# A change to a kernel

A Trainium2 kernel in Tile. Each change is traced through the code before it is run; then its result is given, and at the end why.

## The inputs

From the reference program:

~~~python
D_MODEL = 1024
BATCH = 1
SEQ = 256
DEPTH = 1
DEC_BATCH = 1
DEC_SEQ = 2048
PAST_LEN = 512
GRID_W = 64
EXPAND = 2
D_MIX = EXPAND * D_MODEL
D_SSD = D_MIX // 2
D_CONF = D_MIX - D_SSD
SSD_HEAD_DIM = 64
SSD_HEADS = D_SSD // SSD_HEAD_DIM
SSD_GROUPS = 2
HEADS_PER_GROUP = SSD_HEADS // SSD_GROUPS
D_STATE = 128
SSD_CONV_W = 5
SSD_CONV_CH = D_SSD + 2 * SSD_GROUPS * D_STATE
CHUNK = 128
N_DIR = 2
CONF_CONV_W = 31
EPS = 1e-6
I_Z = D_SSD
I_XBC = I_Z + SSD_CONV_CH
I_DT = I_XBC + N_DIR * SSD_HEADS
I_GA = I_DT + D_CONF
I_GB = I_GA + D_CONF
IN_COLS = I_GB + D_CONF
kernel_name = "hybrid_ssd_conformer_diffusion_step"
_drawn_inputs = setup_inputs
def setup_inputs(seed: int = 0) -> dict:
    key = jax.random.key(seed)
    ks = jax.random.split(key, 24)
    f32 = jnp.float32
    nrm = lambda k, shape, s: jax.random.normal(k, shape, f32) * s
    dt0 = jnp.exp(jax.random.uniform(ks[12], (DEPTH, N_DIR, SSD_HEADS), f32,
                                     np.log(1e-3).astype(np.float32), np.log(1e-1).astype(np.float32)))
    return {
        "x_prompt": nrm(ks[0], (BATCH, SEQ, D_MODEL), 1.0),
        "x_sample": nrm(ks[1], (DEC_BATCH, DEC_SEQ, D_MODEL), 1.0),
        "state_ssd": nrm(ks[2], (DEC_BATCH, DEPTH, N_DIR, SSD_HEADS, SSD_HEAD_DIM, D_STATE), 0.1),
        "c": nrm(ks[3], (DEC_BATCH, D_MODEL), 1.0),
        "c_ctx": nrm(ks[4], (D_MODEL,), 1.0),
        "w_mod": nrm(ks[5], (DEPTH, D_MODEL, 3 * D_MODEL), 0.2 * D_MODEL ** -0.5),
        "b_mod": nrm(ks[6], (DEPTH, 3 * D_MODEL), 0.02),
        "g_pre": 1.0 + nrm(ks[7], (DEPTH, D_MODEL), 0.1),
        "g_post": 1.0 + nrm(ks[8], (DEPTH, D_MODEL), 0.1),
        "w_in": nrm(ks[9], (DEPTH, D_MODEL, IN_COLS), D_MODEL ** -0.5),
        "ssd_conv_w": nrm(ks[10], (DEPTH, SSD_CONV_W, SSD_CONV_CH), SSD_CONV_W ** -0.5),
        "ssd_conv_b": nrm(ks[11], (DEPTH, SSD_CONV_CH), 0.01),
        "ssd_a_log": jnp.log(jax.random.uniform(ks[13], (DEPTH, N_DIR, SSD_HEADS), f32, 1.0, 16.0)),
        "ssd_dt_bias": dt0 + jnp.log(-jnp.expm1(-dt0)),
        "ssd_d": 1.0 + nrm(ks[14], (DEPTH, SSD_HEADS), 0.1),
        "ssd_norm_g": 1.0 + nrm(ks[15], (DEPTH, D_SSD), 0.1),
        "conf_conv_w": nrm(ks[16], (DEPTH, CONF_CONV_W, D_CONF), CONF_CONV_W ** -0.5),
        "conf_conv_b": nrm(ks[17], (DEPTH, D_CONF), 0.01),
        "conf_ln_g": 1.0 + nrm(ks[18], (DEPTH, D_CONF), 0.1),
        "conf_ln_b": nrm(ks[19], (DEPTH, D_CONF), 0.01),
        "w_out": nrm(ks[20], (DEPTH, D_MIX, D_MODEL), D_MIX ** -0.5),
    }
def setup_inputs(seed=0):
    import zlib
    import numpy as np
    out = dict(_drawn_inputs(seed))
    spreads = {}
    factors = {'state_ssd': 8.0,
     'g_post': 5.111,
     'ssd_conv_b': 3.146,
     'ssd_d': 7.882,
     'ssd_norm_g': 5.106,
     'conf_conv_b': 8.0,
     'conf_ln_g': 8.0,
     'conf_ln_b': 64.0}
    for name, (base, spread) in spreads.items():
        noise = np.random.default_rng([zlib.crc32(name.encode()), seed]).standard_normal(out[name].shape)
        drawn = base * np.exp(spread * noise) if base else spread * noise
        out[name] = __import__('jax').numpy.asarray(drawn.astype(out[name].dtype))
    for name, factor in factors.items():
        out[name] = (out[name] * factor).astype(out[name].dtype)
    return out
~~~

## The kernel

This version passes the check below. Parts that the changes do not touch are left out, as marked.

~~~python
from contextlib import ExitStack
import concourse.bass as bass
import concourse.tile as tile
from concourse import mybir
from concourse.masks import make_identity
from concourse._compat import with_exitstack
F32 = mybir.dt.float32
F32R = mybir.dt.float32r
BF16 = mybir.dt.bfloat16
AF = mybir.ActivationFunctionType
ALU = mybir.AluOpType
MUL, ADD, SUB, MAX, MIN = ALU.mult, ALU.add, ALU.subtract, ALU.max, ALU.min
PSUM = bass.MemoryType.PSUM
DRAM = bass.MemoryType.DRAM
P = 128
D = 1024
KT = D // P
NH = 16
HD = 64
NT = 18
# ... lines 21 to 36 stand in the diff
NCOL = 392
NEG = -1.0e30
LN_FLOOR = 2.0611536181902037e-09
def merge(a, na, b, nb):
    steps, x, y = [], 0, 0
    for _ in range(na + nb):
        if y * na >= x * nb and x < na or y >= nb:
            steps.append(a)
            x += 1
        else:
            steps.append(b)
            y += 1
    return steps
def take(gen, n):
    for _ in range(n):
        yield next(gen, None)
@with_exitstack
def backbone_kernel(ctx, tc, xa, xt_in, cols, rows, wconv, conf_b, gp_row, bg_row, state0, w_mod, w_dt, w_in, w_out,
                    y_ctx, y_lat, new_state):
    nc = tc.nc
    V, S, G, T, DMA = nc.vector, nc.scalar, nc.gpsimd, nc.tensor, nc.sync
    const = ctx.enter_context(tc.tile_pool(name="const", bufs=1))
    psp = ctx.enter_context(tc.tile_pool(name="psum", bufs=1, space=PSUM))
    drp = ctx.enter_context(tc.tile_pool(name="dram", bufs=1, space=DRAM))
    def bank(tag, name):
        return psp.tile([P, 512], F32, tag=tag, name=name, bufs=3 if tag == "mm" else 5)
    def dram(name, shape):
# ... lines 64 to 85 stand in the diff
    cv = const.tile([P, NCOL], F32, name="cv")
    DMA.dma_start(cv, cols)
    nhalf = const.tile([P, 1], F32, name="nhalf")
    G.memset(nhalf, -0.5)
    ones = const.tile([P, P], F32, name="ones")
    G.memset(ones, 1.0)
    eTb = const.tile([P, NT, NH], F32, name="eTb")
    S1 = const.tile([P, 2, KT], F32, name="S1")
    SH = const.tile([P, 2, KT], F32, name="SH")
    lnq = const.tile([P, 4, KT], F32, name="lnq")
# ... lines 96 to 100 left out
    bh = lambda t: t.unsqueeze(2).to_broadcast([P, 8, HD])
    def rstd_of(pool, ms, name):
        r = pool.tile([P, 1], F32, tag="rstd", name=name, bufs=4)
# ... lines 104 to 110 stand in the diff
            DMA.dma_start(dst[j * HD:(j + 1) * HD], src.partition_broadcast(HD))
    def state_out(d, Ssrc, pool, tag, bufs):
        for g in range(2):
            ps = bank("ss", f"so{d}{g}")
            for c in range(4):
                T.transpose(ps[:, c * P:(c + 1) * P], Ssrc[g][:, c * P:(c + 1) * P], ident)
            so = pool.tile([P, 512], F32, tag=tag, name=f"son{d}{g}", bufs=bufs)
            S.copy(so, ps)
            DMA.dma_start(new_state[d, g * 8:(g + 1) * 8].rearrange("(c h) p n -> (h p) c n", h=2),
                          so.rearrange("p (c n) -> p c n", n=P))
    def state_in(d, Sdst, st):
        DMA.dma_start(st, state0[d].rearrange("(c h) p n -> (h p) c n", h=2))
        for g in range(2):
            ps = bank("ss", f"si{d}{g}")
            for c in range(4):
                T.transpose(ps[:, c * P:(c + 1) * P], st[:, 4 * g + c, :], ident)
            S.copy(Sdst[g], ps)
# ... lines 128 to 135 stand in the diff
    pa = ph_a.enter_context(tc.tile_pool(name="pa", bufs=1))
# ... lines 137 to 143 stand in the diff
        return cp.tile([P, 1284], F32, tag="c5", name=name, bufs=5)
    rw = pa.tile([P, 64], F32, name="rw")
    dcol = pa.tile([P, 8], F32, name="dcol")
    nega = pa.tile([P, 32], F32, name="nega")
    cwh = pa.tile([P, 72], F32, name="cwh")
    V.tensor_scalar(cwh, cv[:, 0:72], 0.5, None, MUL)
# ... lines 150 to 156 stand in the diff
    Sf = [pa.tile([P, 512], F32, name=f"Sf{g}") for g in range(2)]
    sc = pa.tile([P, 2, 8], F32, name="sc")
    csl = cv[:, C_C:C_C + 16].rearrange("p (a k) -> p a k", k=8)
    S.activation(sc, csl, AF.Tanh, scale=0.5)
    V.tensor_scalar(sc, sc, 0.5, 0.5, MUL, ADD)
# ... lines 162 to 184 stand in the diff
                         start=(k == 0), stop=(k == KT - 1))
            yield
        mc = bank("ss", f"mc{h}")
        mr = slab(f"mr{h}")
        for s in range(4):
            (V.tensor_copy if s % 2 else S.copy)(mr[0:2, s * 256:(s + 1) * 256], mp[32 * s:32 * s + 2, 0:256])
# ... lines 191 to 194 left out
        ks = slice(4 * h, 4 * h + 4)
        bc4 = lambda c: cv[:, c + 4 * h:c + 4 * h + 4].unsqueeze(1).to_broadcast([P, 2, 4])
        V.scalar_tensor_tensor(S1[:, :, ks], m[:, 1], 1.0, bc4(C_BSC), ADD, ADD)
        V.tensor_tensor(S1[:, :, ks], S1[:, :, ks], bc4(C_GPRE), MUL)
# ... lines 199 to 226 stand in the diff
                S.activation(xt, xt, AF.Square, accum_out=ms)
                V.tensor_scalar(ms, ms, 1.0 / D, EPS, MUL, ADD)
# ... lines 229 to 235 stand in the diff
            t = ts.pop(k)
            q = k % 4
            T.matmul(pd[q * 32:(q + 1) * 32, :BN], wdt[:, k, :], t, start=(k < 4), stop=(k >= 4))
# ... lines 239 to 267 stand in the diff
        wl = wp.tile([P, KT, P], F32R, tag="wl", name=f"wl{c0}_{len(wcols)}", bufs=3)
        wh = wp.tile([P, KT, P], F32R, tag="wh", name=f"wh{c0}_{len(wcols)}", bufs=3)
        for u in range(2):
            ks = slice(4 * u, 4 * u + 4)
            wr = wp.tile([P, 4, P], F32, tag="wr", name=f"wr{c0}_{len(wcols)}{u}", bufs=2)
            t = WCOL.index(c0)
            DMA.dma_start(wr.rearrange("p k n -> p (k n)"), w_in[t * P:(t + 1) * P, u * 512:(u + 1) * 512])
            S.copy(wh[:, ks, :], wr)
            G.tensor_tensor(wl[:, ks, :], wr, wh[:, ks, :].bitcast(F32), SUB)
        return wh, wl
    wcols = []
    for half in range(2):
        wcols += [XBC0 + ct * P for ct in range(NCT)]
        for j in range(8):
            wcols += [GB0 + j * P, GA0 + j * P]
        wcols += [Z0 + j * P for j in range(8)] + [GS0 + j * P for j in range(8)]
    wq = []
    def next_w():
        while len(wq) < 3 and wcols:
            wq.append(load_w(wcols.pop(0)))
        return wq.pop(0)
# ... lines 289 to 308 stand in the diff
        S.activation(e, e, AF.Exp, scale=-1.0)
        yield
        V.tensor_scalar(s, e, 2.0, None, ADD)
        V.reciprocal(s, s)
        V.tensor_tensor(s, s, e, MUL)
        V.tensor_tensor(s2, s, s, MUL)
        V.tensor_scalar(q, s2, 1.0 / 15.0, None, MUL)
        for m in (13, 11, 9, 7, 5, 3):
            V.scalar_tensor_tensor(q, q, 1.0 / m, s2, ADD, MUL)
# ... lines 318 to 328 left out
        pc = bank("ss", f"pc{half}")
        pt = bank("ss", f"pt{half}")
        tri = pa.tile([P, 512], F32, tag="sb", name=f"tri{half}", bufs=1)[:, 0:2 * P].rearrange("p (d l) -> p d l", d=2)
        for d in range(2):
            sg = 1 - 2 * d
            G.affine_select(tri[:, d, :], ones, pattern=[[sg, P]], compare_op=ALU.is_ge, fill=0.0, base=0,
# ... lines 335 to 338 left out
        T.matmul(pt[:, 0:n * 32], ones, la, start=True, stop=True)
# ... lines 340 to 343 left out
        V.tensor_copy(tot, pt[:, 0:n * 32].rearrange("p (i h) -> p i h", h=32))
        V.tensor_tensor(ld, ld, lc, SUB)
        V.tensor_tensor(e, ld, tot, ADD)
        S.activation(e, e, AF.Exp)
# ... lines 348 to 355 stand in the diff
            lr = ev(f"lr{half}{a}")
            V.tensor_copy(lr[:w, 0:P], pl[:w, 0:P])
            S.activation(lr[:w, P:2 * P], pl[:w, 0:P], AF.Exp)
            DMA.dma_start(LT[half][a * P:a * P + w, :], lr[:w, 0:P])
            DMA.dma_start(EL[half][a * P:a * P + w, :], lr[:w, P:2 * P])
        yield
    def xbc_unit(half, ct, hb, tails):
        w = next_w()
        raw = slab(f"raw{half}_{ct}")
        if half == 0:
            G.memset(raw[:, 0:2], 0.0)
# ... lines 367 to 382 stand in the diff
        a = slab(f"cva{half}_{ct}")
# ... lines 384 to 390 stand in the diff
        yield
        S.activation(raw[:, :n], a[:, :n], AF.Tanh)
        yield
        V.scalar_tensor_tensor(a[:, :n], raw[:, :n], 1.0, a[:, :n], ADD, MUL)
        DMA.dma_start(XB[half][ct * P:(ct + 1) * P, :], a[:, :n])
        yield
    def xbc_phase(half, first, hb, prep, tails, dtp):
        def tail_step():
            if tails and next(tails[0], 0) == 0:
# ... lines 400 to 406 stand in the diff
                    s += 1
# ... lines 408 to 416 stand in the diff
            next(u, None)
        tail_step()
        m = 0
        for _ in chain(xbc_unit(half, ct, hb, tails) for ct in range(NF, NCT)):
            m += 1
            if m % 5 == 0:
                tail_step()
            if m % 14 == 7:
                next(dtp, None)
        while tails:
            tail_step()
            next(dtp, None)
        for _ in dtp:
            pass
# ... lines 431 to 455 stand in the diff
            wg = big(f"wg{k}")
            DMA.dma_start(wg, w_mod[k * P:(k + 1) * P, 2 * D:3 * D])
            for a in range(2):
                if k == 0:
                    V.tensor_scalar(acc[a][:, :D], wg, sc[:, a, 0:1], None, MUL)
                else:
                    V.scalar_tensor_tensor(acc[a][:, :D], wg, sc[:, a, k:k + 1], acc[a][:, :D], MUL, ADD)
            yield
        br = [slab("bgr0")[0:1, :D], slab("bgr1")[0:1, :D]]
        DMA.dma_start(br[0], bg_row)
        DMA.dma_start(br[1], gp_row)
        for a in range(2):
            for n in range(2):
                ps = bank("ss", f"gp{a}{n}")
                cs = slice(n * 512, (n + 1) * 512)
                T.matmul(ps[0:1, :], ones[:, 0:1], acc[a][:, cs], start=True, stop=True)
                o = big(f"gr{a}{n}")[0:1, :512]
                V.tensor_tensor(o, ps[0:1, :], br[0][:, cs], ADD)
# ... lines 474 to 476 left out
    def ctx_conv(j):
        g = big(f"cg{j}")
        G.memset(g[:, 0:15], 0.0)
        G.memset(g[:, 271:286], 0.0)
# ... lines 481 to 489 left out
        ps = bank("ss", f"cps{j}")
        for t in range(2):
            T.transpose(ps[:, t * P:(t + 1) * P], acc[:, t * P:(t + 1) * P], ident)
        o = g[:, 768:1024]
        S.mul(o, ps[:, :256], 0.5)
# ... lines 495 to 497 left out
    def lat_conv(j, lp, kbuf):
        cbb = lp.tile([P, HD], F32, tag="cbb", name=f"cbb{j}", bufs=2)
        for h in range(2):
            c0 = j * P + h * 64
            DMA.dma_start(cbb[h * 64:(h + 1) * 64], conf_b[c0:c0 + 64].partition_broadcast(64))
# ... lines 503 to 510 left out
        def expand(u):
            kt = kbuf[u % 2]
            for c4 in range(4):
                rs = slice(c4 * 32, (c4 + 1) * 32)
                src = kd[rs].rearrange("p r (h u q) -> u p h q r", h=2, u=4)[u]
                for h in range(2):
                    eng = S.copy if c4 % 2 else V.tensor_copy
# ... lines 518 to 522 left out
        for u in range(4):
            kt = kbuf[u % 2]
            ps = bank("ss", f"cp{j}_{u}")
            for q in range(4):
                for h in range(2):
                    T.matmul(ps[h * 64:(h + 1) * 64, q * P:(q + 1) * P], x[:, h * 16 + u * 4 + q, :], kt[:, h * 4 + q, :],
# ... lines 529 to 532 left out
            V.scalar_tensor_tensor(vt[:, ::-1, u * 16:(u + 1) * 16].rearrange("p r c -> p c r"),
                                   ps.rearrange("p (c r) -> p c r", r=32), 0.5,
                                   cbb[:, u * 16:(u + 1) * 16].unsqueeze(2).to_broadcast([P, 16, 32]), MUL, ADD)
        for h in range(2):
            c0 = j * P + h * 64
# ... lines 538 to 544 stand in the diff
        DMA.dma_start(bc, xb_slice(i, 8, 4))
        el = None
        if i != 0:
            el = pa.tile([P, 8, P], F32, tag="el", name=f"el{i}", bufs=1)
        E = {}
        def load_lb(g, hq):
            for d in range(2):
                lb = pa.tile([P, 4, P], F32, tag=f"lb{d}", name=f"lb{i}{g}{hq}{d}", bufs=4)
                r0 = il * 32 + d * NH + g * 8 + hq * 4
                DMA.dma_start(lb.rearrange("p h l -> p (h l)"),
                              LT[half][r0:r0 + 4, :].rearrange("h l -> (h l)").partition_broadcast(P))
                E[g, hq, d] = lb
        def mask(g, hq):
            if i != 0:
                q = 4 * g + 2 * hq
                for j in range(2):
                    rs = slice(j * HD, (j + 1) * HD)
                    S.activation(el[rs, q:q + 2, :], E[g, hq, 0][rs, j::2, :], AF.Exp)
            for d in range(2):
                sg = 1 - 2 * d
                G.affine_select(E[g, hq, d], E[g, hq, d], pattern=[[0, 4], [sg, P]], compare_op=ALU.is_ge, fill=NEG,
                                base=0, channel_multiplier=-sg)
        def decay(g, hq):
            for d in range(2):
                lb = E[g, hq, d]
                c = d * NH + g * 8 + hq * 4
                for h in range(4):
                    S.activation(lb[:, h, :], lb[:, h, :], AF.Exp, bias=WB[:, i, c + h:c + h + 1])
# ... lines 573 to 576 left out
        xt, px, py, pst, po = {}, {}, {}, {}, {}
        def x_in(g):
            px[g] = bank("ss", f"px{i}{g}")
            for c in range(4):
                T.transpose(px[g][:, c * P:(c + 1) * P], xT[:, 4 * g + c, :], ident)
        def x_out(g):
            xt[g] = pa.tile([P, 512], F32, tag="xt", name=f"xt{i}{g}", bufs=2)
# ... lines 584 to 602 left out
        def off(g):
# ... lines 604 to 632 left out
        def close(g):
            y = yg[g]
            V.tensor_tensor(y, y, py[g].rearrange("p (q l) -> p q l", l=P), ADD)
            if i != 0:
                G.tensor_tensor(y, y, po[g], ADD)
            DMA.dma_start(YP[i][:, g * 512:(g + 1) * 512], y.rearrange("p q l -> p (q l)"))
# ... lines 639 to 700 left out
        close(1)
        yield
        if i == NCTX - 1:
            state_out(0, Sf, pa, "yo", 1)
            state_in(0, Sf, big("sti0").rearrange("p (q n) -> p q n", n=P))
            yield
    def scan(tiles):
        gens = [pass_a(i) for i in tiles]
        live, t = [], 0
        while gens or live:
            if gens and t % 6 == 0:
                live.append(gens.pop(0))
            for g in list(live):
                if next(g, 0) == 0:
                    live.remove(g)
            t += 1
            yield
    def interleave(blocks, side, n):
        done = 0
        total = len(side)
        for a, _ in enumerate(blocks):
            want = min(total, -(-total * (a + 1) // n))
            while done < want:
                next(side[done], None)
                done += 1
        while done < total:
            next(side[done], None)
            done += 1
# ... lines 729 to 731 left out
    def run(gen):
        for _ in gen:
            pass
# ... lines 735 to 743 stand in the diff
    run(modulation(0))
    DMA.dma_start(wdt.rearrange("p k n -> p (k n)"), w_dt)
    for _ in range(4):
        next(prep)
        next(mod)
    next(mod)
    for _ in range(4):
        next(first[0])
        next(first[1])
        next(mod)
    next(prep)
    for _ in range(4):
        next(prep, None)
        next(first[0])
        next(first[1])
    run(prep)
    DMA.dma_start(rw, rows[0:64].partition_broadcast(P))
    for j in range(2):
        DMA.dma_start(dcol[j * HD:(j + 1) * HD],
# ... lines 763 to 776 stand in the diff
                if b > 0:
                    s += 1
                    if s % 2 == 0:
                        next(prep, None)
# ... lines 781 to 791 stand in the diff
    for u in range(2):
# ... lines 793 to 802 stand in the diff
    ph_a.close()
    ph_1 = ExitStack()
    wo1 = ph_1.enter_context(tc.tile_pool(name="wo1", bufs=1))
    p0 = ph_1.enter_context(tc.tile_pool(name="p0", bufs=1))
    WH, WL = {}, {}
    def load_wo(k, pool):
        wl = pool.tile([P, D], F32R, name=f"wol{k}", tag=f"wol{k}")
        wh = pool.tile([P, D], F32R, name=f"woh{k}", tag=f"woh{k}")
        wr = p0.tile([P, D], F32, tag=("yh", "yl")[k % 2], name=f"wst{k}", bufs=2)
        DMA.dma_start(wr, w_out[k * P:(k + 1) * P, :])
        if k < 8:
            g = cv[:, C_NORMG + k:C_NORMG + k + 1]
            S.activation(wh, wr, AF.Copy, scale=g)
            V.scalar_tensor_tensor(wl, wr, g, wh.bitcast(F32), MUL, SUB)
        else:
            S.copy(wh, wr)
            (G if k in (8, 10, 12, 14) else V).tensor_tensor(wl, wr, wh.bitcast(F32), SUB)
        WH[k], WL[k] = wh, wl
# ... lines 821 to 824 left out
    def ssd_pre(i, first):
        ct = p0.tile([P, 2, P], F32, tag="ct", name=f"ct{i}", bufs=1)
        DMA.dma_start(ct, xb_slice(i, 10, 2))
# ... lines 828 to 830 left out
        DMA.dma_start(z, chan_slice(ZS, i))
        if not first:
            el = p1.tile([P, 8, P], F32, tag="el", name=f"elb{i}", bufs=1)
            decay_rows(el, i, 1)
        for g in range(2):
            gs = slice(4 * g, 4 * g + 4)
            st = p1.tile([P, 512], F32, tag="st", name=f"stl{i}{g}", bufs=1)
            DMA.dma_start(st, ST[i][:, g * 512:(g + 1) * 512])
            if not first:
                po = bank("ss", f"qo{i}{g}")
                for q in range(4):
                    T.matmul(po[:, q * P:(q + 1) * P], Sb[g][:, q * P:(q + 1) * P], ct[:, g, :], start=True, stop=True)
                V.tensor_tensor(el[:, gs, :], el[:, gs, :], y8(po), MUL)
                V.tensor_tensor(y[:, gs, :], y[:, gs, :], el[:, gs, :], ADD)
                G.tensor_tensor(b3(Sb[g]), b3(Sb[g]), bh(eTb[:, i, g * 8:(g + 1) * 8]), MUL)
                G.tensor_tensor(Sb[g], Sb[g], st, ADD)
# ... lines 847 to 850 left out
        G.tensor_tensor(z[:, 0:4, :], z[:, 0:4, :], z[:, 4:8, :], ADD)
        G.tensor_tensor(z[:, 0:2, :], z[:, 0:2, :], z[:, 2:4, :], ADD)
        G.tensor_tensor(z[:, 0, :], z[:, 0, :], z[:, 1, :], ADD)
        return y, z
    def ssd_norm(i, yz):
        y, z = yz
        pm = bank("ss", f"pm{i}")
        T.matmul(pm[:, 0:1], z[:, 0, :], ones[:, 0:1], start=True, stop=True)
        ms = p1.tile([P, 1], F32, tag="ms", name=f"yms{i}", bufs=2)
        V.tensor_scalar(ms, pm[:, 0:1], 1.0 / D, 4.0 * EPS, MUL, ADD)
        r = rstd_of(p1, ms, f"yr{i}")
        return y, r, pm
    def ssd_scale(i, yrp):
        y, r, pm = yrp
        T.matmul(pm[:, P:2 * P], r.to_broadcast([P, P]), ident, start=True, stop=True)
        V.tensor_tensor(y, y, pm[:, P:2 * P].unsqueeze(1).to_broadcast([P, 8, P]), MUL)
        return ssd_hl(i, y)
    def ssd_hl(i, y):
        yh = p0.tile([P, 8, P], F32R, tag="yh", name=f"yh{i}", bufs=2)
        yl = p0.tile([P, 8, P], F32R, tag="yl", name=f"yl{i}", bufs=2)
        S.copy(yh, y)
        V.tensor_tensor(yl, y, yh.bitcast(F32), SUB)
# ... lines 873 to 879 stand in the diff
    gg = {}
    def load_gg(a):
        t = p3.tile([P, D], F32, tag="gg", name=f"gg{a}", bufs=1)
        DMA.dma_start(t, GGD[a].partition_broadcast(P))
        gg[a] = t
    def conf_pre(i):
        n = p2.tile([P, D], F32, tag="cn", name=f"cn{i}", bufs=1)
        DMA.dma_start(n, CVC[i * P:(i + 1) * P, :] if i < 2 else CVL[(i - 2) * P:(i - 1) * P, :])
        bs = p2.tile([P, 12], F32, tag="bs", name=f"bs{i}", bufs=2)
        for h in range(2):
            V.bn_stats(bs[:, 6 * h:6 * h + 6], n[:, h * 512:(h + 1) * 512])
        mv = p2.tile([P, 2], F32, tag="mv", name=f"mv{i}", bufs=2)
        V.bn_aggr(mv, bs)
        V.tensor_scalar(mv[:, 1:2], mv[:, 1:2], EPS, None, ADD)
        r = rstd_of(p2, mv[:, 1:2], f"cr{i}")
        V.tensor_scalar(n, n, mv[:, 0:1], r, SUB, MUL)
        return n
    def conf_act(i, n):
        gs = p2.tile([P, 8, P], F32, tag="gs", name=f"gsl{i}", bufs=1)
        DMA.dma_start(gs, chan_slice(GS, i))
        v = p2.tile([P, 8, P], F32, tag="v", name=f"v{i}", bufs=1)
        for g in range(2):
            ps = bank("ss", f"ct{i}{g}")
            th = p2.tile([P, 4, P], F32, tag="th", name=f"th{i}{g}", bufs=1)
            for c in range(4):
                k = 4 * g + c
                T.transpose(ps[:, c * P:(c + 1) * P], n[:, k * P:(k + 1) * P], ident)
            for c in range(4):
                k = 4 * g + c
                pc = ps[:, c * P:(c + 1) * P]
                S.activation(th[:, c, :], pc, AF.Tanh, bias=lnq[:, 1, k:k + 1], scale=lnq[:, 0, k:k + 1])
                if k % 2:
                    S.activation(v[:, k, :], pc, AF.Identity, bias=lnq[:, 3, k:k + 1], scale=lnq[:, 2, k:k + 1])
                else:
                    V.tensor_scalar(v[:, k, :], pc, lnq[:, 2, k:k + 1], lnq[:, 3, k:k + 1], MUL, ADD)
            o = slice(4 * g, 4 * g + 4)
            V.scalar_tensor_tensor(v[:, o, :], th, 1.0, v[:, o, :], ADD, MUL)
            V.tensor_tensor(v[:, o, :], v[:, o, :], gs[:, o, :], MUL)
        return v
    def conf_hl(i, v):
        ph = p2.tile([P, 8, P], F32R, tag="ph", name=f"ph{i}", bufs=1)
        pl = p2.tile([P, 8, P], F32R, tag="pl", name=f"pl{i}", bufs=1)
        S.copy(ph, v)
        V.tensor_tensor(pl, v, ph.bitcast(F32), SUB)
        return ph, pl
    def out_part(pso, hl, k0, k1, ns=(0, 1)):
        a, b = hl
        for k in range(k0, k1):
            for m, (lhs, w) in enumerate(((a, WH[k]), (a, WL[k]), (b, WH[k]))):
# ... lines 929 to 931 left out
    def finish(i, pso, halves):
        x = p3.tile([P, D], F32, tag="xr", name=f"xr{i}", bufs=1)
        DMA.dma_start(x, xa[i * P:(i + 1) * P, :])
        o = p3.tile([P, D], F32, tag="o", name=f"o{i}", bufs=1)
        ms = p3.tile([P, 2], F32, tag="ms2", name=f"oms{i}", bufs=2)
        for n in range(2):
            S.activation(o[:, n * 512:(n + 1) * 512], pso[n], AF.Square, accum_out=ms[:, n:n + 1])
        V.tensor_tensor(ms[:, 0:1], ms[:, 0:1], ms[:, 1:2], ADD)
        V.tensor_scalar(ms[:, 0:1], ms[:, 0:1], 1.0 / D, EPS, MUL, ADD)
        r = rstd_of(p3, ms[:, 0:1], f"or{i}")
        g = gg[1 if i < NCTX else 0]
        for n in range(2):
            cs = slice(n * 512, (n + 1) * 512)
# ... lines 945 to 949 left out
        dst = y_ctx[i * P:(i + 1) * P, :] if i < NCTX else y_lat[(i - NCTX) * P:(i - NCTX + 1) * P, :]
        for cs in (slice(0, 512), slice(512, D)) if halves else (slice(0, D),):
            DMA.dma_start(dst[:, cs], o[:, cs])
    pso = {}
    def banks(i):
# ... lines 955 to 988 stand in the diff
    for a, i in enumerate(order):
        nxt = order[a + 1] if a + 1 < NT else None
        pt = conf_hl(i, v)
        banks(i)
        out_part(pso[i], yh, 0, 3)
        if nxt is not None:
            n = conf_pre(nxt)
        out_part(pso[i], yh, 3, 8)
        out_part(pso[i], pt, 8, 10)
        if nxt is not None:
            yr = ssd_norm(nxt, yz)
            v = conf_act(nxt, n)
        out_part(pso[i], pt, 10, 12)
        if nxt is not None:
            yh = ssd_scale(nxt, yr)
        if nxt is None:
            out_part(pso[i], pt, 12, 16, (0,))
            out_part(pso[i], pt, 12, 16, (1,))
        else:
            out_part(pso[i], pt, 12, 16)
        if a + 2 < NT:
            yz = ssd_pre(order[a + 2], order[a + 2] == NCTX - 1)
# ... lines 1011 to 1014 left out
    ph_1.close()
_SHAPES = [((NCTX * P, D), "float32"), ((LAT, D), "float32"), ((2, NH, HD, P), "float32")]
def kernel(**inputs):
    import numpy as np
    import concourse.bacc as _bacc
# ... lines 1020 to 1022 left out
    cols = np.concatenate(
        [
# ... lines 1025 to 1034 left out
            chan(a["b_mod"][0, :D], 8),
            chan(a["b_mod"][0, D:2 * D], 8),
# ... lines 1037 to 1039 left out
    wpad = np.zeros((D, 64), a["conf_conv_w"].dtype)
# ... lines 1041 to 1043 left out
    part = lambda c, n: a["w_in"][0][:, c:c + n].reshape(KT, P, n).transpose(1, 0, 2).reshape(P, KT * n)
    arrays = {
# ... lines 1046 to 1052 left out
        "bg_row": a["b_mod"][:, 2 * D:],
        "state0": a["state_ssd"][0, 0],
        "w_mod": a["w_mod"][0],
        "w_dt": part(DT0, 32),
        "w_in": np.concatenate([part(c, P) for c in WCOL], axis=0),
# ... lines 1058 to 1064 stand in the diff
    with tile.TileContext(nc, schedule_with_timeline_sim=True) as tc:
        backbone_kernel(tc, *args)
    r = _run(nc, [arrays], core_ids=[0])
    o = [r.results[0][f"out_{i}"] for i in range(3)]
    return o[0].reshape(1, NCTX * P, D), o[1].reshape(1, LAT, D), o[2].reshape(1, 1, 2, NH, HD, P)
~~~

## The check

Each version is built for the chip and then run in the instruction-level simulator with its race detector on. The run must end, and the outputs must be finite and agree with the reference within bounds. A version can fail by a data race, a semaphore race, a deadlock, NaN or inf, wrong values, a read of memory that it has not written, or a refusal by the build. The simulator fills memory that was never written with NaN and refuses most reads of bytes that still belong to an earlier tile. Tile gives a tile its slot at its first write; tiles of one tag take their slots in the order in which the code first writes them, while other ready work may be reordered; a deadlock over slots is found when the kernel is built.

## Change 1, to the kernel above

~~~diff
--- before.py
+++ after.py
@@ -21,16 +21,19 @@
 NCTX = 2
 LAT = 2048
 EPS = 1e-6
-HTILES = 9
-BLK = 3
-BN = BLK * P
+HT = (10, 8)
+TOK = (0, 256, 768, 1280, 1792)
+BNS = (256, 512, 512, 512, 512)
+ORDER = ((1, 2, 0), (3, 4))
+SLOT = (0, 1, 2, 1, 2)
+RAWO = (2, 260, 772, 130, 642)
 NF = 3
 PREP = 16
 Z0, XBC0, DT0, GA0, GB0, GS0 = 0, 1024, 2560, 2592, 3616, 4640
 WCOL = [c + j * 128 for c, n in ((XBC0, 12), (GA0, 8), (GB0, 8), (Z0, 8), (GS0, 8)) for j in range(n)]
 NCT = 12
-N1 = 1026
-N2 = 1280
+N1 = 1280
+N2 = 1152
 CW = 31
 C_CONVW, C_CONVB, C_GPRE, C_NORMG, C_LNG, C_LNB = 0, 60, 72, 80, 88, 96
 C_CONFW, C_CONFB, C_C, C_BSH, C_BSC = 104, 352, 360, 376, 384
@@ -64,22 +67,24 @@
         return drp.tile(shape, F32, tag=name, name=name)
     XB = [dram(f"xb{h}", [NCT * P, n]) for h, n in ((0, N1), (1, N2))]
     HALO = dram("halo", [NCT, P, 130])
-    ZS = [dram(f"zs{h}", [D, HTILES * P]) for h in range(2)]
+    ZS = [dram(f"zs{h}", [D, HT[h] * P]) for h in range(2)]
     GL = [dram(f"gl{j}", [P, NT * P]) for j in range(KT)]
-    GS = [dram(f"gs{h}", [D, HTILES * P]) for h in range(2)]
+    GS = [dram(f"gs{h}", [D, HT[h] * P]) for h in range(2)]
     CVC = dram("cvc", [NCTX * P, D])
     CVL = dram("cvl", [LAT, D])
     YP = [dram(f"yp{i}", [P, D]) for i in range(NT)]
     ST = [dram(f"st{i}", [P, D]) for i in range(NT)]
-    LT = [dram(f"lt{h}", [HTILES * 32, P]) for h in range(2)]
-    EL = [dram(f"el{h}", [HTILES * 32, P]) for h in range(2)]
+    LT = [dram(f"lt{h}", [HT[h] * 32, P]) for h in range(2)]
+    EL = [dram(f"el{h}", [HT[h] * 32, P]) for h in range(2)]
     GGD = dram("ggd", [2, D])
     def xb_slice(i, c0, n):
-        h = 0 if i < 8 else 1
-        off = i * P if i < 2 else (258 + (i - 2) * P if i < 8 else (i - 8) * P)
+        h = 0 if i < 9 else 1
+        off = i * P if i < 2 else (258 + (i - 2) * P if i < 9 else (i - 9) * P)
         return XB[h][c0 * P:(c0 + n) * P, off:off + P].rearrange("(c p) t -> p c t", p=P)
+    def place(i):
+        return (0, i) if i < HT[0] else (1, i - HT[0])
     def chan_slice(buf, i):
-        h, il = i // HTILES, i % HTILES
+        h, il = place(i)
         return buf[h][:, il * P:(il + 1) * P].rearrange("(c p) t -> p c t", p=P)
     ident = const.tile([P, P], F32, name="ident")
     make_identity(nc, ident)
@@ -104,7 +109,7 @@
         G.tensor_tensor(r, ms, nhalf, ALU.pow)
         return r
     def decay_rows(dst, i, d):
-        h, il = i // HTILES, i % HTILES
+        h, il = place(i)
         r0 = il * 32 + d * NH
         for j in range(2):
             src = EL[h][r0:r0 + NH, :].rearrange("(q j) l -> j q l", j=2)[j]
@@ -128,8 +133,8 @@
     ph_h = ExitStack()
     wp = ph_h.enter_context(tc.tile_pool(name="wp", bufs=1, side="right"))
     evp = ph_h.enter_context(tc.tile_pool(name="evp", bufs=1, side="right"))
-    ph_b = [ExitStack() for _ in range(BLK)]
-    hps = [None] * BLK
+    ph_b = [ExitStack() for _ in range(3)]
+    hps = [None] * 3
     for b in (2, 1, 0):
         hps[b] = ph_b[b].enter_context(tc.tile_pool(name=f"hp{b}", bufs=1, side="right"))
     ph_a = ExitStack()
@@ -137,7 +142,7 @@
     ph_c = ExitStack()
     cp = ph_c.enter_context(tc.tile_pool(name="cp", bufs=1, side="right"))
     def ev(name):
-        return evp.tile([P, BN], F32, tag="ev", name=name, bufs=3)
+        return evp.tile([P, 512], F32, tag="ev", name=name, bufs=3)
     def big(name):
         return cp.tile([P, D], F32, tag="x4", name=name, bufs=3)
     def slab(name):
@@ -150,7 +155,7 @@
     cfb2 = pa.tile([P, 8], F32, name="cfb2")
     V.tensor_scalar(cfb2, cv[:, C_CONFB:C_CONFB + 8], 2.0, None, MUL)
     wdt = pa.tile([P, KT, 32], F32, name="wdt")
-    DT = pa.tile([P, HTILES, 32], F32, name="DT")
+    DT = pa.tile([P, HT[0], 32], F32, name="DT")
     WB = pa.tile([P, NT, 32], F32, name="WB")
     WS = pa.tile([P, NT, 32], F32, name="WS")
     eTf = pa.tile([P, NT, NH], F32, name="eTf")
@@ -162,23 +167,21 @@
     V.tensor_tensor(sc, sc, csl, MUL)
     xin = {}
     def load_x(b):
-        for t in range(BLK):
-            i = b * BLK + t
+        for i in range(TOK[b] // P, (TOK[b] + BNS[b]) // P):
             xin[i] = cp.tile([P, D], F32, tag="x4", name=f"xin{i}", bufs=3)
             DMA.dma_start(xin[i], xa[i * P:(i + 1) * P, :])
     def modulation(h):
         mp = bank("mm", f"mp{h}")
         for k in range(KT):
-            if h == 1 and k in (3, 4):
-                wm = pa.tile([P, 2, 512], F32, tag=("xT", "el")[k - 3], name=f"wm{h}_{k}", bufs=1)
-            elif h == 1 and k > 4:
+            if h == 1 and k in (4, 5):
+                wm = pa.tile([P, 2, 512], F32, tag=("xT", "el")[k - 4], name=f"wm{h}_{k}", bufs=1)
+            elif h == 1 and k > 5:
                 wm = cp.tile([P, 2, 512], F32, tag="x4", name=f"wm{h}_{k}", bufs=3)
             else:
-                if k % 3 == 0:
-                    b, tag = ((1, "a"), (1, "b"), (2, "a"), (2, "b"))[3 * h + k // 3]
-                    wms, n = hps[b].tile([P, 3, 2, 512], F32, tag=tag, name=f"wm{h}_{k}"), 0
-                wm = wms[:, n]
-                n += 1
+                w = 2 if h else 4
+                if k % w == 0:
+                    wms = hps[0 if h else 2].tile([P, w, 2, 512], F32, tag="ab"[k // w], name=f"wm{h}_{k}")
+                wm = wms[:, k % w]
             DMA.dma_start(wm, w_mod[k * P:(k + 1) * P, 0:2 * D].rearrange("p (s c) -> p s c", s=2)[:, :, h * 512:(h + 1) * 512])
             for s in range(4):
                 T.matmul(mp[32 * s:32 * s + 2, 0:256], sc[:, :, k], wm[:, s // 2, s % 2 * 256:s % 2 * 256 + 256],
@@ -199,28 +202,31 @@
         V.tensor_tensor(SH[:, :, ks], m[:, 0], bc4(C_BSH), ADD)
         yield
     def hprep(b, out):
-        hh = hps[b % 3].tile([P, KT, BN], F32R, tag="a", name=f"hh{b}")
-        hl = hps[b % 3].tile([P, KT, BN], F32R, tag="b", name=f"hl{b}")
-        out.append((hh, hl))
+        o, BN = TOK[b], BNS[b]
+        nt = BN // P
+        hh = hps[SLOT[b]].tile([P, KT, BN], F32R, tag="a", name=f"hh{b}")
+        hl = hps[SLOT[b]].tile([P, KT, BN], F32R, tag="b", name=f"hl{b}")
+        out[b] = (hh, hl)
+        a = 1 if b == 0 else 0
         rs = []
         ts = {}
         def load_t(k):
             ts[k] = pa.tile([P, 512], F32, tag=f"lb{k % 2}", name=f"ht{b}_{k}", bufs=4)[:, :BN]
-            DMA.dma_start(ts[k], xt_in[k * P:(k + 1) * P, b * BN:(b + 1) * BN])
-        if b == 0:
-            pms = [bank("ss", f"pms{t}") for t in range(BLK)]
+            DMA.dma_start(ts[k], xt_in[k * P:(k + 1) * P, o:o + BN])
+        if b == 1:
+            pms = [bank("ss", f"pms{t}") for t in range(nt)]
             for k in range(KT):
                 load_t(k)
-                sq = ev(f"sq{k}")
+                sq = ev(f"sq{k}")[:, :BN]
                 S.activation(sq, ts[k], AF.Square)
-                for t in range(BLK):
+                for t in range(nt):
                     T.matmul(pms[t][:, 0:1], sq[:, t * P:(t + 1) * P], ones[:, 0:1], start=(k == 0), stop=(k == KT - 1))
         else:
             load_x(b)
-        for t in range(BLK):
-            i = b * BLK + t
-            ms = evp.tile([P, 1], F32, tag="ms", name=f"ms{i}", bufs=3)
-            if b == 0:
+        for t in range(nt):
+            i = o // P + t
+            ms = evp.tile([P, 1], F32, tag="ms", name=f"ms{i}", bufs=4)
+            if b == 1:
                 V.tensor_scalar(ms, pms[t][:, 0:1], 1.0 / D, EPS, MUL, ADD)
             else:
                 xt = xin.pop(i)
@@ -229,7 +235,7 @@
             rs.append(rstd_of(evp, ms, f"xr{i}"))
         yield
         pr = bank("ss", f"pr{b}")
-        for t in range(BLK):
+        for t in range(nt):
             T.matmul(pr[:, t * P:(t + 1) * P], rs[t].to_broadcast([P, P]), ident, start=True, stop=True)
         pd = bank("ss", f"pd{b}")
         def split(k):
@@ -239,29 +245,27 @@
             V.tensor_copy(hh[:, k, :], t)
             (V if k % 4 == 3 else G).tensor_tensor(hl[:, k, :], t, hh[:, k, :].bitcast(F32), SUB)
         for k in range(KT):
-            if b > 0:
+            if b != 1:
                 load_t(k)
             t = ts[k]
             V.tensor_tensor(t, t, pr[:, :BN], MUL)
-            parts = ((0, 256, 1), (256, BN, 0)) if b == 0 else ((0, BN, 0),)
-            for c0, c1, a in parts:
-                S.activation(t[:, c0:c1], t[:, c0:c1], AF.Identity, bias=SH[:, a, k:k + 1], scale=S1[:, a, k:k + 1])
-            if k > 0 and not (b == 0 and k == 4):
+            S.activation(t, t, AF.Identity, bias=SH[:, a, k:k + 1], scale=S1[:, a, k:k + 1])
+            if k > 0 and not (b == 1 and k == 4):
                 split(k - 1)
-            if b == 0 and k == 3:
+            if b == 1 and k == 3:
                 split(k)
             yield
         split(KT - 1)
         yield
         d4 = ev(f"d4_{b}")
-        S.copy(d4, pd[:, :BN])
+        S.copy(d4[:, :BN], pd[:, :BN])
         yield
         pt = bank("ss", f"pdt{b}")
-        for t in range(BLK):
+        for t in range(nt):
             T.transpose(pt[:, t * P:(t + 1) * P], d4[:, t * P:(t + 1) * P], ident)
         yield
-        t0 = (b % BLK) * BLK
-        V.tensor_reduce(DT[:, t0:t0 + BLK, :], pt[:, :BN].rearrange("p (t q h) -> p t h q", t=BLK, q=4),
+        t0 = place(o // P)[1]
+        V.tensor_reduce(DT[:, t0:t0 + nt, :], pt[:, :BN].rearrange("p (t q h) -> p t h q", t=nt, q=4),
                         mybir.AxisListType.X, ADD)
         yield
     def load_w(c0):
@@ -289,20 +293,21 @@
     def mm_cm(ps, w, h):
         wh, wl = w
         hh, hl = h
+        BN = hh.shape[2]
         for k in range(KT):
             T.matmul(ps[:, :BN], wh[:, k, :], hh[:, k, :], start=(k == 0), stop=False)
             T.matmul(ps[:, :BN], wh[:, k, :], hl[:, k, :], start=False, stop=False)
             T.matmul(ps[:, :BN], wl[:, k, :], hh[:, k, :], start=False, stop=(k == KT - 1))
             yield
     def dt_post(half):
-        n = HTILES
-        sl = slice(half * n, half * n + n)
+        n = HT[half]
+        sl = slice(half * HT[0], half * HT[0] + n)
         tb = pa.tile([P, D], F32, tag="el", name=f"dtb{half}", bufs=1)
         dt = pa.tile([P, 512], F32, tag="yo", name=f"dtv{half}", bufs=1)[:, 0:n * 32].rearrange("p (i h) -> p i h", h=32)
-        v = DT
+        v = DT[:, 0:n, :]
         f3 = lambda t, o: t[:, o:o + n * 32].rearrange("p (i h) -> p i h", h=32)
         e, ld = WS[:, sl, :], WB[:, sl, :]
-        s, q, s2 = f3(tb, 0), f3(tb, 288), f3(tb, 576)
+        s, q, s2 = f3(tb, 0), f3(tb, 320), f3(tb, 640)
         lc, tot, la = s, q, s2
         V.tensor_tensor(v, v, rw[:, 0:32].unsqueeze(1).to_broadcast([P, n, 32]), ADD)
         V.scalar_tensor_tensor(e, v, -1.0, v, MUL, MAX)
@@ -348,8 +353,8 @@
         S.activation(eTf[:, sl, :], tot[:, :, 0:NH], AF.Exp)
         S.activation(eTb[:, sl, :], tot[:, :, NH:32], AF.Exp)
         yield
-        lcf = tb[:, 0:288]
-        for a in range(3):
+        lcf = tb[:, 0:n * 32]
+        for a in range(-(-n // 4)):
             w = min(4, n - 4 * a) * 32
             pl = bank("ss", f"pl{half}{a}")
             T.transpose(pl[:w, 0:P], lcf[:, a * P:a * P + w], ident)
@@ -367,16 +372,11 @@
             G.memset(raw[:, 258:260], 0.0)
         else:
             DMA.dma_start(raw[:, 0:130], HALO[ct])
-            G.memset(raw[:, 1282:1284], 0.0)
-        for b in range(BLK):
+            G.memset(raw[:, 1154:1156], 0.0)
+        for b in ORDER[half]:
             ps = bank("mm", f"xp{half}_{ct}_{b}")
             yield from mm_cm(ps, w, hb[b])
-            if half == 0 and b == 0:
-                S.copy(raw[:, 2:258], ps[:, 0:256])
-                S.copy(raw[:, 260:388], ps[:, 256:384])
-            else:
-                o = (4 if half == 0 else 130) + b * BN
-                S.copy(raw[:, o:o + BN], ps[:, 0:BN])
+            S.copy(raw[:, RAWO[b]:RAWO[b] + BNS[b]], ps[:, 0:BNS[b]])
         tails.append(conv5(half, ct, raw))
     def conv5(half, ct, raw):
         n = N1 if half == 0 else N2
@@ -384,7 +384,7 @@
         S.activation(a[:, :n], raw[:, 0:n], AF.Identity, bias=cwh[:, C_CONVB + ct:C_CONVB + ct + 1],
                      scale=cwh[:, ct * 5:ct * 5 + 1])
         if half == 0:
-            DMA.dma_start(HALO[ct], raw[:, 1026:1156])
+            DMA.dma_start(HALO[ct], raw[:, 1154:1284])
         yield
         for t in range(1, 5):
             V.scalar_tensor_tensor(a[:, :n], raw[:, t:t + n], cwh[:, ct * 5 + t:ct * 5 + t + 1], a[:, :n], MUL, ADD)
@@ -400,7 +400,8 @@
                 tails.pop(0)
                 if tails:
                     next(tails[0], 0)
-        for b in range(BLK):
+        nb = len(ORDER[half])
+        for b in range(nb):
             s = 0
             for u in first:
                 for _ in range(8):
@@ -408,9 +409,9 @@
                     if half == 0 and b == 0 and u is not first[-1]:
                         continue
                     next(u)
-                    if b < BLK - 1 and s * PREP // (8 * NF) > (s - 1) * PREP // (8 * NF):
+                    if b < nb - 1 and s * PREP // (8 * NF) > (s - 1) * PREP // (8 * NF):
                         next(prep[b], None)
-            if b < BLK - 1:
+            if b < nb - 1:
                 for _ in prep[b]:
                     pass
         for u in first:
@@ -431,25 +432,26 @@
     def gab_unit(half, j, hb):
         wb = next_w()
         wa = next_w()
-        for b in range(BLK):
+        for b in ORDER[half]:
+            BN, o = BNS[b], TOK[b]
             pg = bank("mm", f"gb{half}_{j}_{b}")
             yield from mm_cm(pg, wb, hb[b])
-            th = ev(f"gth{half}_{j}_{b}")
+            th = ev(f"gth{half}_{j}_{b}")[:, :BN]
             S.activation(th, pg[:, :BN], AF.Tanh, scale=0.5)
             pa_ = bank("mm", f"ga{half}_{j}_{b}")
             yield from mm_cm(pa_, wa, hb[b])
             V.scalar_tensor_tensor(th, th, 1.0, pa_[:, :BN], ADD, MUL)
-            o = (half * BLK + b) * BN
             DMA.dma_start(GL[j][:, o:o + BN], th)
-    def silu_unit(half, c0, dst, j, hb):
+    def silu_unit(half, c0, dst, j, hb, order=None):
         w = next_w()
-        for b in range(BLK):
+        for b in order or ORDER[half]:
+            BN, o = BNS[b], TOK[b] - half * HT[0] * P
             ps = bank("mm", f"sp{half}_{c0}_{j}_{b}")
             yield from mm_cm(ps, w, hb[b])
-            th = ev(f"sth{half}_{c0}_{j}_{b}")
+            th = ev(f"sth{half}_{c0}_{j}_{b}")[:, :BN]
             S.activation(th, ps[:, :BN], AF.Tanh, scale=0.5)
             V.scalar_tensor_tensor(th, th, 1.0, ps[:, :BN], ADD, MUL)
-            DMA.dma_start(dst[half][j * P:(j + 1) * P, b * BN:(b + 1) * BN], th)
+            DMA.dma_start(dst[half][j * P:(j + 1) * P, o:o + BN], th)
     def gate_rows():
         acc = [slab(f"gacc{a}") for a in range(2)]
         for k in range(KT):
@@ -538,7 +540,7 @@
             DMA.dma_start(CVL[:, c0:c0 + 64].rearrange("(r w) c -> w r c", w=64), vt[h * 64:(h + 1) * 64])
         yield
     def pass_a(i):
-        half, il = i // HTILES, i % HTILES
+        half, il = place(i)
         xT = pa.tile([P, 8, P], F32, tag="xT", name=f"xT{i}", bufs=1)
         DMA.dma_start(xT, xb_slice(i, 0, 8))
         bc = pa.tile([P, 4, P], F32, tag="bc", name=f"bc{i}", bufs=2)
@@ -735,9 +737,9 @@
     def post(half, nb):
         return chain([gab_unit(half, j, hb) for j in range(8)] + [silu_unit(half, Z0, ZS, j, hb) for j in range(8)]
                      + [silu_unit(half, GS0, GS, j, hb) for j in range(nb)])
-    hb = []
+    hb = {}
     mod = modulation(1)
-    prep = hprep(0, hb)
+    prep = hprep(1, hb)
     tails = []
     first = [xbc_unit(0, ct, hb, tails) for ct in range(NF)]
     next(prep)
@@ -763,14 +765,13 @@
                       rows[64:80].rearrange("(q j) -> j q", j=2)[j].partition_broadcast(HD))
     S.activation(nega, rw[:, 32:64], AF.Exp)
     V.tensor_scalar(nega, nega, -1.0, None, MUL)
-    xbc_phase(0, first, hb, [hprep(1, hb), hprep(2, hb)], tails, dt_post(0))
+    xbc_phase(0, first, hb, [hprep(2, hb), hprep(0, hb)], tails, dt_post(0))
     extra = chain([gate_rows()] + [ctx_conv(j) for j in range(8)])
-    interleave(post(0, 6), merge(scan(range(8)), 52, extra, 9 + 8 * 7), 90 * 8)
-    hb2 = []
-    last = [silu_unit(0, GS0, GS, 6, hb), silu_unit(0, GS0, GS, 7, hb)]
-    prep = hprep(3, hb2)
+    interleave(post(0, 6), merge(scan(range(9)), 58, extra, 9 + 8 * 7), 90 * 8)
+    last = [silu_unit(0, GS0, GS, j, hb, (1, 2, 0)) for j in (6, 7)]
+    prep = hprep(3, hb)
     s = 0
-    for b in range(BLK):
+    for b in range(3):
         for u in last:
             for _ in range(8):
                 next(u)
@@ -781,11 +782,11 @@
     for u in last:
         run(u)
     run(prep)
-    hb = hb2
     tails = []
     first = [xbc_unit(1, ct, hb, tails) for ct in range(NF)]
-    xbc_phase(1, first, hb, [hprep(4, hb), hprep(5, hb)], tails, dt_post(1))
+    xbc_phase(1, first, hb, [hprep(4, hb)], tails, dt_post(1))
     ph_c.close()
+    ph_b[0].close()
     ph_l = ExitStack()
     lp = ph_l.enter_context(tc.tile_pool(name="lp", bufs=1, side="right"))
     kbuf = [lp.tile([P, 8, P], F32, name=f"kbuf{u}") for u in range(2)]
@@ -793,10 +794,10 @@
         G.memset(kbuf[u], 0.0)
     blocks = post(1, 5)
     extra = chain([lat_conv(j, lp, kbuf) for j in range(8)])
-    sc_ = scan(range(8, NT))
-    run(take(blocks, 32))
-    interleave(take(blocks, 32), [sc_] * 4, 32)
-    interleave(take(blocks, 66 * 8), merge(sc_, 60, extra, 8 * 6), 66 * 8)
+    sc_ = scan(range(9, NT))
+    run(take(blocks, 24))
+    interleave(take(blocks, 24), [sc_] * 4, 24)
+    interleave(take(blocks, 344), merge(sc_, 54, extra, 8 * 6), 344)
     run(sc_)
     run(extra)
     ph_l.close()
@@ -873,7 +874,7 @@
         return yh, yl
     for k in range(6):
         load_wo(k, wo1)
-        run(take(blocks, 6))
+        run(take(blocks, 5))
     state_in(1, Sb, p0.tile([P, 8, P], F32, tag="yl", name="sti1", bufs=2))
     p1 = ph_1.enter_context(tc.tile_pool(name="p1", bufs=1))
     order = list(range(NT - 1, NCTX - 1, -1)) + [1, 0]
@@ -955,34 +956,32 @@
         pso[i] = [bank("ss" if i % 2 and q else "mm", f"op{i}_{q}") for q in range(2)]
     i = order[0]
     wo2 = ph_1.enter_context(tc.tile_pool(name="wo2", bufs=1))
-    run(take(blocks, 6))
+    run(take(blocks, 5))
     yz = ssd_pre(i, False)
-    run(take(blocks, 6))
-    load_wo(6, wo2)
+    run(take(blocks, 5))
+    for k in range(6, 9):
+        load_wo(k, wo2)
+        run(take(blocks, 8))
     run(blocks)
     last = [silu_unit(1, GS0, GS, j, hb) for j in range(5, 8)]
-    for b in range(BLK):
-        for u in last:
+    for b in range(2):
+        for n, u in enumerate(last):
             run(take(u, 8))
-        if b == 0:
-            yr = ssd_norm(i, yz)
-            ph_b[0].close()
-            wo3 = ph_1.enter_context(tc.tile_pool(name="wo3", bufs=1))
-            for k in range(7, 10):
-                load_wo(k, wo3)
-        if b == 1:
-            yh = ssd_scale(i, yr)
-            ph_b[1].close()
-            p2 = ph_1.enter_context(tc.tile_pool(name="p2", bufs=1))
-            n = conf_pre(i)
+            if b == 0 and n == 1:
+                yr = ssd_norm(i, yz)
+            if b == 1 and n == 0:
+                ph_b[1].close()
+                p2 = ph_1.enter_context(tc.tile_pool(name="p2", bufs=1))
+                yh = ssd_scale(i, yr)
+                nrm = conf_pre(i)
     for u in last:
         run(u)
-    v = conf_act(i, n)
+    v = conf_act(i, nrm)
     ph_b[2].close()
     ph_h.close()
     p3 = ph_1.enter_context(tc.tile_pool(name="p3", bufs=1))
     wo4 = ph_1.enter_context(tc.tile_pool(name="wo4", bufs=1, side="right"))
-    for k in range(10, 16):
+    for k in range(9, 16):
         load_wo(k, wo4)
     load_gg(0)
     yz = ssd_pre(order[1], False)
@@ -1058,7 +1057,7 @@
         "w_out": a["w_out"][0],
     }
     arrays = {f"in_{k}": np.ascontiguousarray(v) for k, v in arrays.items()}
-    nc = _bacc.Bacc("TRN2", target_bir_lowering=False, num_devices=1)
+    nc = _bacc.Bacc("TRN2", target_bir_lowering=False, num_devices=1, dynamic_dma_scratch_size=1024)
     args = [nc.dram_tensor(k, v.shape, mybir.dt.from_np(v.dtype), kind="ExternalInput").ap() for k, v in arrays.items()]
     for i, (shape, dtype) in enumerate(_SHAPES):
         args.append(nc.dram_tensor(f"out_{i}", shape, mybir.dt.from_np(np.dtype(dtype)), kind="ExternalOutput").ap())
~~~

### Trace

1. Hunks in order.
- Constants: five blocks `BNS`, halves of 10 and 8 tiles, `N1=1280`, `N2=1152`.
- DRAM `ZS/GS/LT/EL` are sized by `HT`; `xb_slice` splits at 9; `place` is new.
- `ev` grows to 512 columns, `DT` to 10 tiles.
- `load_x` loads up to 4 tiles of tag `x4`; `modulation` restages `wm` in `hps[2]`, `hps[0]`.
- `hprep`: slot `SLOT[b]`, 4 `pms` banks, `ms` bufs 4, block 1 first.
- `mm_cm` takes BN from `hh`; `dt_post` offsets become 0/320/640.
- `xbc_unit`, `conv5`: `RAWO`, new memset, new `HALO` window.
- `xbc_phase`, `gab_unit`, `silu_unit` follow `ORDER`.
- Driver: new step counts, `ph_b[0].close()` earlier, `load_wo` regrouped, DMA scratch 1024 bytes.

2. Is every `raw` column written before `conv5` reads it?
- Half 0: memsets 0:2 and 258:260; block 0 at 2:258, block 1 at 260:772, block 2 at 772:1284. Taps read `raw[:, t:t + 1280]`, highest column 1283 of 1284.
- Latent token t sits at raw 260+t, output 258+t. `xb_slice(8)` covers 1026:1154, tokens 768..895, inside 1280.
- `HALO` takes raw 1154:1284, tokens 894..1023.
- Half 1: halo 0:130, block 3 at 130:642 (token 1280−256=1024), block 4 at 642:1154, zeros 1154:1156. The highest read is 1151+4=1155.
- Output 0 is centred on token 896=(9−2)·128, matching `(i - 9) * P`; tile 17 ends at 1152.
No gap and no shift.

3. `DT` and `dt_post`. `t0` is 2 (4 tiles) for block 1, 6 (4) for block 2, 0 (2) for block 0, so 0..9 are written before `dtp` first advances, after the `prep` loops. Blocks 3 and 4 give 0 and 4, covering `DT[:, 0:8]`. `tb` ends at 640+320=960 of 1024; `pt[:, 0:320]` fits a bank. For n=10, `a`=0,1,2 has w=128,128,64, filling 320 rows of `LT[0]`; for n=8 two trips fill 256. Tile 9 reads `LT[0]` rows 288..319 and `XB[1]`, both written before `scan(range(9, NT))`. Lines 318–328, 335–338 and 340–343 are left out.

4. `modulation` staging. h=0: w=4, tags a and b of `hps[2]`, 4·2·512·4 = 16 KiB, equal to `hh2`. h=1: k=0..3 use `hps[0]` a and b at 8 KiB, equal to `hh0`; k=4,5 use `xT`, `el`; k=6,7 use `x4`. Block 1 sits in `hps[1]`, which `modulation` no longer touches. `hprep(2)` and `hprep(0)` first write their slots in `xbc_phase`, after the nine `next(mod)` have traced all readers.

5. Can four-tile blocks deadlock on slots?
- `pms`: 4 of 5 `ss` banks, each released by its `V.tensor_scalar(ms, ...)` before `pr`, `pd`, `mc`.
- `lb0`, `lb1`: block 1 holds 4+4 tiles with bufs 4.
- `rstd`: four `rs` live until the `pr` matmuls; bufs is 4, exactly enough.
- `x4`: 4 loads on 3 slots. `xin9` needs the slot of `xin6`, whose only reader `S.activation(xt, xt, AF.Square, ...)` depends on the `xin6` load and on an `ms` slot from block 1, not on `xin9`.
Each wait has a producer that does not depend on the waiter.

6. Operands at BN=512. `ps[:, :512]`, `pd[q*32:(q+1)*32, :512]` and `pr` fill exactly one bank. The Trainium skill (TensorE: Matmul & The Clock Gate) gives 128×512 as the largest moving operand for every dtype. For block 0, `d4[:, :256]` is written and only nt=2 transposes read it. `a = 1` for block 0 keeps the context modulation on tokens 0..255.

7. Is `hb[b]` present when read? A unit touches its next block on its ninth `next`. Half 0: trip 0 drains `hprep(2)`, trip 1 drains `hprep(0)`, matching (1,2,0). Half 1: nb=2, only `prep[0]=hprep(4)` is indexed.

8. Slot reuse of `hh/hl`. `hprep(3)` writes `hps[1]`; it advances only for `b > 0`, after both `last` units traced their 8 block-1 steps. `post(0, 6)` has 384+192+144=720=90·8 steps and is exhausted by `enumerate`. `hprep(4)` writes `hps[2]` after `run(u)`. Old readers precede new writers in both cases.

9. Block 0 is now last in `gab_unit`: does `ctx_conv(j)` read `GL[j]` too early? The block-0 store is traced at step 48(j+1)+1. The side list has 58+65=123 steps over 720. `ctx_conv(0)` starts at extra step 9, merge index 18, block step 106, against 49. For j=7: extra step 58, x=52 (58·58=3364<3380), index 110, step 644, against 385. The write leads by more than 50 steps throughout; the read itself is in left-out lines 481–489.

10. `lat_conv(j)` needs `gab_unit(1, j)`, finished at step 32(j+1)+1. It starts after 48 steps plus its merge position among 102 over 344. j=0: index 1, step 52 against 33. j=3: y=21, x=24, index 45, step 48+152=200 against 129. j=6: y=42, x=48, index 90, step 48+304=352 against 225. j=7 starts only in `run(extra)`, after step 392, against 257. All reads follow their stores.

11. Scan counts. One tile starts every 6 steps: 8 tiles took 52, so 9 take 58; half 1 gives 4+54=58 and `run(sc_)` drains any rest. `post(1, 5)` has 256+128+80=464 steps. `ssd_pre(17)` is traced at 392+30+5=427; the last `ZS[1]` store is at step 385. `conf_act(17)` reads `GS[1]` after `run(u)` has stored j=5..7.

12. Pool closes. The right stack is wp, evp, hp2, hp1, hp0, cp. `ph_c` closes, then hp0, whose last reader was half 0. `ph_b[1].close()` at b=1, n=0 follows the three units' block-3 matmuls from b=0. hp2 closes after `run(u)`. `load_wo` covers 0..5, 6..8, 9..15. `yh17/yl17` hold one of two slots while `wst9..15` cycle through the other, each released by its own split.

13. Space, as a difference, since parts of the total are left out. Phase A: `hps` goes from 72 to 80 KiB, `ev` from 4608 to 6144 bytes, `DT` +128: about +9.7 KiB. Tail before hp1 closes: 48+24+64=136 KiB against 128, plus `ev`: +9.5 KiB. After it: 72+32=104 against 80+24=104. The Trainium skill (SBUF — State Buffer) puts the descriptor scratch at 16 KiB; a size of 1024 frees 15 KiB, which exceeds the growth by over 5 KiB. That scratch serves GpSimd-issued DMAs, and every printed `dma_start` is on `nc.sync`. How the builder treats the argument is not printed.

14. Forecast. No step reaches a fault. The riskiest new accesses are the half-1 taps up to column 1155, closed by `G.memset(raw[:, 1154:1156], 0.0)`, and the four live `rs`, closed by `bufs=4` on `rstd`. The residual risks are a refusal over space or the scratch argument, then a slot deadlock with `rstd` and `lb` exactly full, then a fixed count of 9 in the left-out lines of `dt_post`. A pass is expected.

Verdict before the run: it passes the check (chance of passing: 80 in 100).

### Result

The version deadlocked.

~~~text
DeadlockException: Deadlock detected!
Tile cva1_5_8117 (needed by I-8118, InstActivation from kernel.py::384) is waiting for a slot of tag 'c5' of pool 'cp' (bufs=5); all of that tag's slots are held by raw1_5_7778, raw1_6_7852, raw1_7_7933, raw1_8_8015, raw1_9_8101.
Tile lb10000_8797 (needed by I-8798, InstDMACopy from kernel.py::556) is waiting for a slot of tag 'lb0' of pool 'pa' (bufs=4); all of that tag's slots are held by lb9000_8468, lb9010_8549, lb9100_8603, lb9110_8656.
Tile lb11001_9264 (needed by I-9265, InstDMACopy from kernel.py::556) is waiting for a slot of tag 'lb1' of pool 'pa' (bufs=4); all of that tag's slots are held by lb10001_8799, lb10011_8961, lb10101_9042, lb10111_9108.
Tile wr2720_280_8370 (needed by I-8371, InstDMACopy from kernel.py::278) is waiting for a slot of tag 'wr' of pool 'wp' (bufs=2); all of that tag's slots are held by wr3744_290_8360, wr3744_291_8364.
Tile wh3744_29_8359 (needed by I-8362, InstTensorCopy from kernel.py::279) is waiting for a slot of tag 'wh' of pool 'wp' (bufs=3); all of that tag's slots are held by wh2432_32_8092, wh2592_30_8237, wh3616_31_8164.
Tile xp1_11_4_8278 (needed by I-8279, InstMatmult from kernel.py::298) is waiting for a slot of tag 'mm' of pool 'psum' (bufs=3); all of that tag's slots are held by xp1_10_3_8176, xp1_10_4_8206, xp1_11_3_8249.
If the tiles on a line above must be live at the same time, raise bufs= for their tag or give some of them another tag.
  line 1064, in kernel: with tile.TileContext(nc, schedule_with_timeline_sim=True) as tc:
~~~

## Trying a fix

The message has `cva1_5` waiting for tag `c5` while `raw1_5` to `raw1_9` fill its five slots. Tail `i` ends only after its `cva` tile is written. One tail takes four `tail_step` calls, so at `m % 5` the tile `cva1_i` is written at `m` = 20i. The change cut a half-1 unit from 24 steps to 16, so `raw1_(i+4)` is written at 16i + 17. For i = 5 these are 100 and 97: `raw1_9` takes the last slot first. Half 0 keeps 24 steps and stays ahead. The waits on `mm`, `wh` and `wr`, and likely on both `lb` tags, follow from it. The repair must retire one tail per 16 steps: a call every fourth step in half 1. More `c5` slots would spend space and leave the lag growing.

~~~diff
--- before.py
+++ after.py
@@ -421,5 +421,5 @@
         for _ in chain(xbc_unit(half, ct, hb, tails) for ct in range(NF, NCT)):
             m += 1
-            if m % 5 == 0:
+            if m % (5 - half) == 0:
                 tail_step()
             if m % 14 == 7:
~~~

In half 1 `cva1_i` is now written at m = 16i, always before `raw1_(i+4)` at 16i + 17, so at most four raw slabs precede it, and half 0 is unchanged. No tile is added and no space total moves. The new risk is small: conv work comes earlier beside `dt_post(1)`. The larger one is a fault hidden so far, in the `lb` tags, the tail pools or the smaller DMA scratch. A pass is expected. Chance of passing: 77 in 100.

The patched version passed the check.

The run confirms that `m % (5 - half)` clears the deadlock, and the check met no second fault behind it; the patched version was not run on a chip. It cures the fault and gives up no part of the change. "The repair must retire one tail per 16 steps" overstates: that rate is no exact requirement, and six `c5` slots would also cover these twelve tiles. The step counts guess that the left-out `chain` adds none.

## Why change 1 failed

The check's description and `bufs=5` on `slab` decide it: tiles of one tag are first written in code order, so five live `raw` slabs before the `cva` write that alone lets the oldest of them go cannot resolve.

Before the change the same line was safe, because a unit lasted 24 steps against 20 per retired tail.

On a chip. The build stops while the instructions are being ordered, so no program exists and nothing reaches a chip.

The trace in hindsight. Step 5 asked "Can four-tile blocks deadlock on slots?", checked `pms`, `lb`, `rstd` and `x4`, and closed with "Each wait has a producer that does not depend on the waiter." It never counted tag `c5`. Step 7 entered `xbc_phase` but stopped at "nb=2, only `prep[0]=hprep(4)` is indexed", short of the `chain(xbc_unit(...))` loop where the unchanged `m % 5` meets the shorter unit. Steps 9 to 11 recounted the driver's pacing, but this constant lay outside the diff and was skipped. Apart from the body of `chain`, the deciding facts were printed: `bufs=5` on `slab`, four yields in `conv5`, and 8 yields per block in `mm_cm`. Step 14 named a slot deadlock as a residual risk, but on `rstd` and `lb`, which were not the cause. Its claim "No step reaches a fault." rested on steps that had left `c5` uncounted, and its forecast "A pass is expected." was wrong.

To carry over. When a change alters how many steps a producer generator or its consumer takes, recount every unchanged pacing constant between them (here `m % 5`) as steps per tile made against steps per tile retired. Then count the live tiles of the shared tag at each first write against `bufs`, above all where input and output slabs share that tag.
